# A change to a kernel

A Trainium2 kernel in Tile. Each change is traced through the code before it is run; then its result is given, and at the end why.

## The inputs

From the reference program:

~~~python
D_MODEL = 2048
BATCH = 1
SEQ = 256
DEPTH = 1
N_META = 16
HEAD_DIM = 128
FOX_HEADS = 8
SB_HEADS = 8
FOX_WIDTH = FOX_HEADS * HEAD_DIM
SB_WIDTH = SB_HEADS * HEAD_DIM
D_FF = 5632
Q_BLOCK = 128
RMS_EPS = 1e-6
FFN_RESIDUAL_WEIGHT = 0.5
FORGET_BIAS_INIT = 3.0
IN_SIZES = [FOX_WIDTH, FOX_WIDTH, FOX_WIDTH, FOX_HEADS,
            SB_WIDTH, SB_WIDTH, SB_WIDTH,
            D_MODEL, D_MODEL]
IN_PROJ_WIDTH = sum(IN_SIZES)
IN_SPLIT_POINTS = [int(v) for v in np.cumsum(IN_SIZES)[:-1]]
kernel_name = "hybrid_fox_stickbreak_macaron"
_drawn_inputs = setup_inputs
def setup_inputs(seed: int = 0) -> dict:
    key = jax.random.key(seed)
    ks = jax.random.split(key, 20)
    f32 = jnp.float32
    nrm = lambda k, shape, fan_in: jax.random.normal(k, shape, f32) * (fan_in ** -0.5)
    gain = lambda k, shape: 1.0 + 0.02 * jax.random.normal(k, shape, f32)
    return {
        "x": jax.random.normal(ks[0], (BATCH, SEQ, D_MODEL), f32),
        "meta_tokens": jax.random.normal(ks[1], (N_META, D_MODEL), f32),
        "ffn1_norm": gain(ks[2], (DEPTH, D_MODEL)),
        "ffn1_w_gate": nrm(ks[3], (DEPTH, D_MODEL, D_FF), D_MODEL),
        "ffn1_w_up": nrm(ks[4], (DEPTH, D_MODEL, D_FF), D_MODEL),
        "ffn1_w_down": nrm(ks[5], (DEPTH, D_FF, D_MODEL), D_FF),
        "mix_norm": gain(ks[6], (DEPTH, D_MODEL)),
        "w_in": nrm(ks[7], (DEPTH, D_MODEL, IN_PROJ_WIDTH), D_MODEL),
        "b_forget": FORGET_BIAS_INIT + 0.1 * jax.random.normal(ks[8], (DEPTH, FOX_HEADS), f32),
        "fox_q_norm": gain(ks[9], (DEPTH, FOX_HEADS, HEAD_DIM)),
        "fox_k_norm": gain(ks[10], (DEPTH, FOX_HEADS, HEAD_DIM)),
        "w_branch_fox": nrm(ks[11], (DEPTH, FOX_WIDTH, D_MODEL), FOX_WIDTH),
        "w_branch_sb": nrm(ks[12], (DEPTH, SB_WIDTH, D_MODEL), SB_WIDTH),
        "w_out": nrm(ks[13], (DEPTH, D_MODEL, D_MODEL), D_MODEL),
        "ffn2_norm": gain(ks[14], (DEPTH, D_MODEL)),
        "ffn2_w_gate": nrm(ks[15], (DEPTH, D_MODEL, D_FF), D_MODEL),
        "ffn2_w_up": nrm(ks[16], (DEPTH, D_MODEL, D_FF), D_MODEL),
        "ffn2_w_down": nrm(ks[17], (DEPTH, D_FF, D_MODEL), D_FF),
    }
def setup_inputs(seed=0):
    import zlib
    import numpy as np
    out = dict(_drawn_inputs(seed))
    spreads = {}
    factors = {'ffn1_norm': 6.221,
     'mix_norm': 5.869,
     'b_forget': 19.374,
     'fox_q_norm': 8.0,
     'fox_k_norm': 8.0,
     'ffn2_norm': 7.493}
    for name, (base, spread) in spreads.items():
        noise = np.random.default_rng([zlib.crc32(name.encode()), seed]).standard_normal(out[name].shape)
        drawn = base * np.exp(spread * noise) if base else spread * noise
        out[name] = __import__('jax').numpy.asarray(drawn.astype(out[name].dtype))
    for name, factor in factors.items():
        out[name] = (out[name] * factor).astype(out[name].dtype)
    return out
~~~

## The kernel

This version passes the check below. Parts that the changes do not touch are left out, as marked.

~~~python
from contextlib import ExitStack
import concourse.bass as bass
import concourse.tile as tile
from concourse import mybir
from concourse._compat import with_exitstack
from concourse.masks import make_identity
F32 = mybir.dt.float32
F32R = mybir.dt.float32r
AF = mybir.ActivationFunctionType
ALU = mybir.AluOpType
AX = mybir.AxisListType
PSUM = bass.MemoryType.PSUM
DRAM = bass.MemoryType.DRAM
P = 128
D = 2048
KT = D // P
DFF = 5632
FT = DFF // P
NR = 256
NM = 16
NT = NR + NM
HD = 128
EPS = 1e-6
NEG = -(2.0 ** 100)
SCALE = HD ** -0.5
LN_EXP = "natural_log_exp_and_others"
V_BUFS = 24
SLOT = 1152
RAW_BUFS = 5
SPLIT_BUFS = 3
LOAD_AHEAD = 6
SECOND_AHEAD = 9
SUMS_PACE = 0.94
SUMS_FROM = 20
PRE_BUFS = 9
F_BUFS = 8
SPLIT_AHEAD = 2
class Block:
    def __init__(self, w, row0, kts, col0, cols, rhs, n, evac, by_token=False, before=None, stacked=0):
        self.stacked = stacked
        self.w, self.row0, self.kts, self.col0, self.cols = w, row0, kts, col0, cols
        self.rhs, self.n, self.evac, self.by_token, self.before = rhs, n, evac, by_token, before
@with_exitstack
def hybrid_layer(ctx: ExitStack, tc: tile.TileContext, x, meta_tokens, ffn1_norm, ffn1_w_gate, ffn1_w_up,
                 ffn1_w_down, mix_norm, w_in, b_forget, fox_q_norm, fox_k_norm, w_branch_fox, w_branch_sb,
                 w_out, ffn2_norm, ffn2_w_gate, ffn2_w_up, ffn2_w_down, out):
    nc = tc.nc
    act, dve, pe = nc.scalar, nc.vector, nc.tensor
    out = out[0]
    cp = ctx.enter_context(tc.tile_pool(name="const", bufs=1))
    phases = []
    def phase(title):
        if phases:
            phases.pop().release()
        if title:
            phases.append(tc.alloc_tile_pool(name=title, reuse_waits="tile"))
    vp = ctx.enter_context(tc.tile_pool(name="vals", bufs=V_BUFS))
    wp = ctx.enter_context(tc.tile_pool(name="weights", bufs=SPLIT_BUFS))
    tp = ctx.enter_context(tc.tile_pool(name="temps", bufs=1))
    psp = ctx.enter_context(tc.tile_pool(name="psum", bufs=8, space=PSUM))
    dp = ctx.enter_context(tc.tile_pool(name="scratch", bufs=1, space=DRAM))
    phase("sums")
    uid = [0]
    def name(tag):
        uid[0] += 1
        return f"{tag}_{uid[0]}"
    def slot(shape, dt):
        return vp.tile(shape, dt, tag="v", name=name("v"))
    class Wide:
        def __init__(self):
            t = slot([P, SLOT], F32R)
            a, b = (t[:, c:c + 2 * NT].rearrange("p (m t) -> p m t", m=2) for c in (32, SLOT - 2 * NT))
            self.of = ((a[:, 0, :], a[:, 1, :], a), (b[:, 1, :], b[:, 0, :], b))
    class Even:
        def __init__(self, n):
            t = slot([P, 2, 2, n], F32R)
            self.of = [(t[:, i, 0, :], t[:, i, 1, :], t[:, i, :, :]) for i in range(2)]
            self.tile = t
    def operand(n):
        return Wide() if n == NT else Even(n)
    def temp(shape, dt, tag, bufs=1):
        return tp.tile(shape, dt, tag=tag, name=name(tag), bufs=bufs)
    def ptile(shape, dt, tag, bufs=1):
        return phases[-1].tile(shape, dt, tag=tag, name=name(tag), bufs=bufs)
    def aux():
        return psp.tile([P, 512], F32, tag="ps", name=name("aux"))
    def const(shape, dt, tag):
        return cp.tile(shape, dt, tag=tag, name=tag)
    lanes = {k: [] for k in ("misc", "prep", "attend", "turn")}
    waits = dict.fromkeys(lanes, 0)
    def tick():
        for k, lane in lanes.items():
            if waits[k]:
                waits[k] -= 1
            while lane and not waits[k]:
                try:
                    waits[k] = next(lane[0]) or 1
                except StopIteration:
                    lane.pop(0)
    def drain(*which):
        while any(lanes[k] for k in which):
            tick()
    ident = const([P, P], F32, "ident")
    make_identity(nc, ident)
    ones = const([P, P], F32, "ones")
    nc.gpsimd.memset(ones[:], 1.0)
    eps_c = const([P, 1], F32, "eps")
    nc.gpsimd.memset(eps_c[:], EPS)
    grow = const([64, P], F32, "grow")
    grow1 = const([16, P], F32, "grow1")
    nc.scalar.dma_start(grow1[:], ffn1_norm.rearrange("o (k p) -> (o k) p", p=P))
    for i, g in enumerate((ffn1_norm, mix_norm, ffn2_norm)):
        nc.gpsimd.dma_start(grow[16 * i:16 * i + 16, :], g.rearrange("o (k p) -> (o k) p", p=P))
    nc.gpsimd.dma_start(grow[48:56, :], fox_q_norm[0])
    nc.gpsimd.dma_start(grow[56:64, :], fox_k_norm[0])
    bfg = const([8, 1], F32, "bfg")
    nc.gpsimd.dma_start(bfg[:], b_forget.rearrange("o h -> h o"))
    exps = []
    def tables():
        return tc.keep_in_program_order(act.preload_act_table_set(LN_EXP)).ins
    gcol1 = const([P, 16], F32, "gcol1")
    gcol = const([P, 64], F32, "gcol")
    gq = const([P, 8], F32, "gq")
    def other_constants():
        yield 8
        g_ps = aux()
        pe.transpose(g_ps[:, :64], grow[:], ident[:64, :64])
        dve.tensor_copy(gcol[:], g_ps[:, :64])
        dve.tensor_scalar(gq[:], gcol[:, 48:56], SCALE, None, op0=ALU.mult)
        yield
    ac = {}
    def open_attention():
        phase("attention")
        for n in ("onesr", "urev", "urevm", "negone"):
            ac[n] = ptile([P, P], F32R, n)
        ac["smask"] = ptile([P, 2, NR], F32, "smask")
        ac["pw"] = ptile([P, 2, 384], F32, "pw")
        nc.gpsimd.memset(ac["pw"][:, :, NT:], 0.0)
        lanes["misc"].append(attention_constants())
    def attention_constants():
        tc.keep_in_program_order(dve.tensor_copy(ac["onesr"][:], ones[:]))
        tc.keep_in_program_order(dve.tensor_scalar(ac["negone"][:], ones[:], -1.0, None, op0=ALU.mult))
        nc.gpsimd.memset(ac["smask"][:], 0.0)
        strictly_before(ac["smask"], NEG)
        yield 4
        t = ptile([P, 2, NT], F32, "F3")
        nc.gpsimd.memset(t[:, :, :P], 0.0)
        nc.gpsimd.memset(t[:, 0, :P], -1.0)
        nc.gpsimd.affine_select(t[:, 0, :P], t[:, 0, :P], pattern=[[-1, P]], compare_op=ALU.is_ge,
# ... lines 150 to 161 left out
    def strictly_before(t, fill):
        for i in range(2):
            nc.gpsimd.affine_select(t[:, i, :], t[:, i, :], pattern=[[1, NR]], compare_op=ALU.is_gt,
                                    fill=fill, base=-128 * i, channel_multiplier=-1)
    def split(hi, lo, src):
        act.activation(hi, src, AF.Copy)
        dve.tensor_tensor(lo, src, hi.bitcast(F32), op=ALU.subtract)
    def rsqrt_newton(dst, y, half):
        dve.tensor_tensor(dst, y, y, op=ALU.mult)
        dve.tensor_tensor(dst, dst, half, op=ALU.mult)
        dve.scalar_tensor_tensor(dst, dst, 1.5, y, op0=ALU.add, op1=ALU.mult)
    def split_stacked(hi, lo, src, n, p0):
        act.activation(hi, src, AF.Copy)
        dve.tensor_tensor(lo[:, :n], src[:, :n], hi[:, :n].bitcast(F32), op=ALU.subtract)
        stack(hi[:, n:], src[:, n:], p0)
    def stack(hi, src, p0):
        ps = slice(p0, p0 + 32)
        dve.tensor_tensor(hi[ps], src[ps], hi[ps].bitcast(F32), op=ALU.subtract)
    def copies_of_meta(t, c):
        nc.gpsimd.memset(t[:, c + NM:c + P], 0.0)
        to = t[:, c + 32:c + 96].rearrange("p (a b) -> p a b", a=2)[:, :, :NM]
        nc.gpsimd.tensor_copy(to, t[:, c:c + NM].unsqueeze(1).to_broadcast([P, 2, NM]))
    def pair(t, k):
        return t.of[k % 2][:2]
    class Norm:
        def __init__(self, g0, n, wide=True):
            self.g0, self.n, self.wide = g0, n, wide
            self.parts = []
            self.acc = temp([P, NT], F32, "sqacc")
            self.done, self.then, self.lag = False, None, 11
            self.r = temp([P, NT], F32, "rbc", bufs=2) if wide else None
            self.rtok = temp([P, 2], F32, "rtok", bufs=2)
        def tile_of(self, kt):
            if kt % 2 == 0:
                self.parts.append(operand(self.n))
            return pair(self.parts[kt // 2], kt)
        def add(self, kt, src):
# ... lines 199 to 206 left out
            else:
                s = temp([P, NT], F32, "sq", bufs=2)[:, :self.n]
                act.activation(s, src, AF.Square)
                dve.tensor_tensor(acc, acc, s, op=ALU.add)
# ... lines 211 to 213 left out
        def finish(self):
            if self.wide:
                self.by_feature()
                yield 2
            self.by_token()
            self.done = True
            yield 1
            if self.then:
                yield from self.then()
        def by_token(self):
            ps = aux()
            for i in range(2):
                pe.matmul(ps[:, i:i + 1], self.acc[:, i * P:(i + 1) * P], ones[:, :1], start=True, stop=True)
            half = temp([P, 4], F32, "st", bufs=4)
            y = temp([P, 4], F32, "st", bufs=4)
            dve.tensor_scalar(half[:, :2], ps[:, :2], -0.5 / D, -0.5 * EPS, op0=ALU.mult, op1=ALU.add)
            with tc.issue_after(tables()):
                act.activation(y[:, :2], ps[:, :2], AF.Ln, scale=1.0 / D, bias=eps_c[:])
            act.activation(y[:, :2], y[:, :2], AF.Exp, scale=-0.5)
            rsqrt_newton(self.rtok[:], y[:, :2], half[:, :2])
        def by_feature(self):
            n, ps = self.n, aux()
            pe.matmul(ps[:, :n], ones[:], self.acc[:, :n], start=True, stop=True)
            y = temp([P, NT], F32, "sq", bufs=2)[:, :n]
            half = temp([P, NT], F32, "half")[:, :n]
            with tc.issue_after(tables()):
                act.activation(y, ps[:, :n], AF.Ln, scale=1.0 / D, bias=eps_c[:])
            act.activation(y, y, AF.Exp, scale=-0.5)
            dve.tensor_scalar(half, ps[:, :n], -0.5 / D, -0.5 * EPS, op0=ALU.mult, op1=ALU.add)
            rsqrt_newton(self.r[:, :n], y, half)
        def rhs(self, kt):
            return self.parts[kt // 2].of[kt % 2]
    res = [slot([P, 4, NT], F32) for _ in range(4)]
    def resid(kt):
        return res[kt // 4][:, kt % 4, :]
# ... lines 249 to 257 left out
    def load_x(c):
        t = slot([P, 2, 256], F32)
        q = nc.sync.dma_start(t[:], x[0][:, c * 256:(c + 1) * 256].rearrange("(t p) d -> p t d", p=P))
        xs.append(t)
        return q
    def load_meta(h):
        return nc.sync.dma_start(ms[:, h, :],
                                 meta_tokens[:, h * 1024:(h + 1) * 1024].rearrange("t (k p) -> k t p", p=P))
    def warm_up(n):
        p = aux()
        for i in range(n):
            pe.matmul(p[:, :P], warm, warm, start=True, stop=True)
    def first_gains():
        g_ps = aux()
        pe.transpose(g_ps[:, :16], grow1[:], ident[:16, :16])
        dve.tensor_copy(gcol1[:], g_ps[:, :16])
    def first_meta(p, h):
        pe.transpose(p[:, h * P:(h + 1) * P], ms[:, h, :], ident[:])
        ks = slice(h * KT // 2, (h + 1) * KT // 2)
        t = p[:, :2 * P].rearrange("p (k t) -> p k t", t=NM)[:, ks, :]
        g = gcol1[:][:, ks].unsqueeze(2).to_broadcast([P, KT // 2, NM])
        dve.tensor_tensor(mgain[:, ks, :], t, g, op=ALU.mult)
    def first_transposes(c):
        ps = [aux(), aux()]
        for i in range(2):
            for j in range(2):
                pe.transpose(ps[i][:, j * P:(j + 1) * P], xs[c][:, j, i * P:(i + 1) * P], ident[:])
        return ps
    def first_parts(kt, p):
        hi, lo = norm1.tile_of(kt)
        g = gcol1[:, kt:kt + 1]
        act.activation(hi[:, :NR], p[:, :NR], AF.Copy, scale=g)
        dve.scalar_tensor_tensor(lo[:, :NR], p[:, :NR], g, hi[:, :NR].bitcast(F32), op0=ALU.mult, op1=ALU.subtract)
    def first_meta_parts(c):
        for kt in (2 * c, 2 * c + 1):
            src = mgain[:, kt, :]
            hi, lo = (a[:, NR:] for a in pair(norm1.parts[c], kt))
            act.activation(hi, src, AF.Copy)
            dve.tensor_tensor(lo, src, hi.bitcast(F32), op=ALU.subtract)
    def first_residual(c, ps):
        for i in range(2):
            dve.tensor_copy(resid(2 * c + i)[:, :NR], ps[i][:, :NR])
    def first_norm(c):
        ps = first_transposes(c)
        for i in range(2):
            first_parts(2 * c + i, ps[i])
        first_meta_parts(c)
        split_unit(c)
        first_residual(c, ps)
        for i in {1: (0, 1), 4: (4, 5), 5: (6,), 6: (7,), 7: ()}.get(c, (c,)):
            first_squares(i)
        if c == 2:
            meta_squares()
# ... lines 311 to 314 left out
        ps = first_transposes(0)
# ... lines 316 to 328 left out
    def first_squares(c):
        for j in range(2):
            s = temp([P, 256], F32, "sq", bufs=2)
            act.activation(s[:], xs[c][:, j, :], AF.Square, accum_out=sums[:, j, c:c + 1])
    def meta_squares():
        dve.tensor_reduce(msel, ident[:].rearrange("p (k t) -> p t k", t=NM), axis=AX.X, op=ALU.add)
        for h in range(2):
            s = temp([P, 256], F32, "sq", bufs=2)
            act.activation(s[:, :P], ms[:, h, :], AF.Square, accum_out=msum[:, h:h + 1])
    def first_factors():
        a = temp([P, 4], F32, "st", bufs=4)
        y = temp([P, 4], F32, "st", bufs=4)
        half = temp([P, 4], F32, "st", bufs=4)
        pm = aux()
        for h in range(2):
            pe.matmul(pm[:NM, :1], msel, msum[:, h:h + 1], start=h == 0, stop=h == 1)
        dve.memset(a[:], 1.0)
        dve.tensor_reduce(a[:, 0:2], sums[:, 0:2, :], axis=AX.X, op=ALU.add)
        dve.tensor_copy(a[:NM, 2:3], pm[:NM, :1])
        act.activation(y[:], a[:], AF.Ln, scale=1.0 / D, bias=eps_c[:])
        act.activation(y[:], y[:], AF.Exp, scale=-0.5)
        dve.tensor_scalar(half[:], a[:], -0.5 / D, -0.5 * EPS, op0=ALU.mult, op1=ALU.add)
        rsqrt_newton(a[:], y[:], half[:])
        diag = temp([P, NT], F32, "half")
        for j in range(2):
            dve.tensor_scalar(diag[:, j * P:(j + 1) * P], ident[:], a[:, j:j + 1], None, op0=ALU.mult)
        dve.tensor_scalar(diag[:NM, NR:NT], ident[:NM, :NM], a[:NM, 2:3], None, op0=ALU.mult)
        yield 11
        p = aux()
        pe.matmul(p[:, :NR], ones[:], diag[:, :NR], start=True, stop=True)
        pe.matmul(p[:, NR:NT], ones[:NM, :], diag[:NM, NR:NT], start=True, stop=True)
        dve.tensor_copy(norm1.r[:], p[:, :NT])
        norm1.done = True
        yield 2
    blocks = []
    def turn(u, dest, t0):
        yield 6
        for j0 in range(0, 4, 2):
            p = aux()
            for j in range(2):
                for i in range(2):
                    c = (j0 + j) * P
                    pe.transpose(p[:, (2 * j + i) * P:(2 * j + i + 1) * P], u[:, i, c:c + P], ident[:])
            h = operand(NR)
            split(h.tile[:, :, 0, :], h.tile[:, :, 1, :], p[:].rearrange("p (j t) -> p j t", j=2))
            dest[(t0 + j0) // 2] = h
            yield 2
    def ffn(norm_of, n, wg, wu, wd, parts, down):
        hs = {}
        def gate_up(part, tiles):
            for b0 in range(0, len(tiles), 4):
                sil = {}
                def begin(b0=b0, sil=sil):
                    sil["t"] = slot([P, 4, n], F32)
                def ev_gate(j, ps, sil=sil):
                    s = sil["t"][:, j, :]
                    assert norm_of().done
                    dve.tensor_tensor(s, ps[:, :n], norm_of().r[:, :n], op=ALU.mult)
                    act.activation(s, s, AF.Silu)
                def ev_up(j, ps, b0=b0, sil=sil, part=part):
                    if j % 2 == 0:
                        hs[part, b0 + j] = operand(n)
                    hi, lo = pair(hs[part, b0 + j // 2 * 2], j)
                    s = sil["t"][:, j, :]
                    u = temp([P, NT], F32, "sq", bufs=2)[:, :n]
                    dve.tensor_tensor(u, ps[:, :n], norm_of().r[:, :n], op=ALU.mult)
                    dve.tensor_tensor(u, u, s, op=ALU.mult)
                    split(hi, lo, u)
                rhs = lambda kt: norm_of().rhs(kt)
                col = tiles[b0] * P
                gate_begin = begin
                def ev_gate0(j, ps, begin=gate_begin, ev=ev_gate):
                    if j == 0:
                        begin()
                    ev(j, ps)
                blocks.append(Block(wg, 0, KT, col, 512, rhs, n, ev_gate0))
                blocks.append(Block(wu, 0, KT, col, 512, rhs, n, ev_up))
        t0 = 0
        for part, count in enumerate(parts):
            tiles = list(range(t0, t0 + count))
            gate_up(part, tiles)
            for c in range(4):
                def rhs(kt, part=part):
                    return hs[part, kt // 2 * 2].of[kt % 2]
                blocks.append(Block(wd, t0 * P, count, c * 512, 512, rhs, n,
                                    (lambda j, ps, part=part, c=c: down(part, c, j, ps))))
            t0 += count
    norms = {}
    PARTS = (24, 20)
    def down1(part, c, j, ps):
        kt = 4 * c + j
        r = resid(kt)
        dve.scalar_tensor_tensor(r, ps[:, :NT], 0.5, r, op0=ALU.mult, op1=ALU.add)
        if part == len(PARTS) - 1:
            if kt == 0:
                norms["mix"] = Norm(16, NT)
            norms["mix"].add(kt, r)
    ffn(lambda: norm1, NT, ffn1_w_gate[0], ffn1_w_up[0], ffn1_w_down[0], PARTS, down1)
    wi = w_in[0]
    mix = lambda: norms["mix"]
    mrhs = lambda kt: mix().rhs(kt)
    rreal = lambda: mix().r[:, :NR]
    negc_d = dp.tile([8, NT], F32, tag="negc", name="negc")
    cq = const([P, 2, 8], F32, "cq")
    def ev_forget(j, ps):
        z = ptile([8, NT], F32, "t528", bufs=4)
        a = ptile([8, NT], F32, "t528", bufs=4)
        c = ptile([8, NT], F32, "t528", bufs=4)
        act.activation(a[:], ps[32:40, :NT], AF.Copy)
        dve.tensor_tensor(z[:], a[:], ps[:8, :NT], op=ALU.add)
        dve.tensor_tensor(z[:], z[:], mix().r[:8, :], op=ALU.mult)
        dve.tensor_scalar(z[:], z[:], bfg[:], None, op0=ALU.add)
        act.activation(a[:], z[:], AF.Abs)
        act.activation(a[:], a[:], AF.Exp, scale=-1.0)
        act.activation(a[:], a[:], AF.Ln, bias=1.0)
        dve.scalar_tensor_tensor(z[:], z[:], 0.0, a[:], op0=ALU.min, op1=ALU.subtract)
        dve.tensor_tensor_scan(c[:, NR:], ones[:8, :NM], z[:, NR:], 0.0, op0=ALU.mult, op1=ALU.add)
        for i in range(2):
            s = slice(i * P, (i + 1) * P)
            last = c[:, NT - 1:NT] if i == 0 else c[:, P - 1:P]
            dve.tensor_tensor_scan(c[:, s], ones[:8, :], z[:, s], last, op0=ALU.mult, op1=ALU.add)
        dve.tensor_scalar(a[:], c[:], -1.0, None, op0=ALU.mult)
        nc.gpsimd.dma_start(negc_d[:], a[:])
        lanes["misc"].append(columns(c))
    def columns(c):
        yield 12
        pc = aux()
        for i in range(2):
            pe.transpose(pc[:, i * 8:(i + 1) * 8], c[:, i * P:(i + 1) * P], ident[:8, :8])
        dve.tensor_copy(cq[:].rearrange("p a h -> p (a h)"), pc[:, :16])
    heads = {}
    def fox_evac(which, h0):
        def ev(j, ps):
            if which == "q":
                heads["f", h0 + j] = slot([P, 912], F32)
            t = heads["f", h0 + j]
            if which == "q":
                dve.tensor_tensor(t[:, NT:NT + NR], ps[:, :NR], rreal(), op=ALU.mult)
            elif which == "k":
                dve.tensor_tensor(t[:, :NT], ps[:, :NT], mix().r[:], op=ALU.mult)
            else:
                dve.tensor_tensor(t[:, 528:528 + NT], ps[:, :NT], mix().r[:], op=ALU.mult)
                copies_of_meta(t, 784)
                start_head(fox_prep, fox_attend, h0 + j, t)
        return ev
    def sb_evac(which, h0):
        def ev(j, ps):
            if which == "q":
                heads["s", h0 + j] = slot([P, 1024], F32)
            t = heads["s", h0 + j]
            if which == "q":
                dve.scalar_tensor_tensor(t[:, 384:640], ps[:, :NR], SCALE, rreal(), op0=ALU.mult, op1=ALU.mult)
            elif which == "k":
                dve.tensor_tensor(t[:, :NT], ps[:, :NT], mix().r[:], op=ALU.mult)
                copies_of_meta(t, NR)
            else:
                dve.tensor_tensor(t[:, 640:640 + NT], ps[:, :NT], mix().r[:], op=ALU.mult)
                copies_of_meta(t, 640 + NR)
                start_head(sb_prep, sb_attend, h0 + j, t)
        return ev
    o_slots = {}
    def o_of(kind, h):
        if (kind, h // 2) not in o_slots:
            o_slots[kind, h // 2] = operand(NR)
        return pair(o_slots[kind, h // 2], h)
    def values(v):
        pv = aux()
        for i in range(3):
            pe.transpose(pv[:, i * P:(i + 1) * P], v[:, i * P:(i + 1) * P], ident[:])
        vh = ptile([P, 384], F32R, "vh", bufs=2)
        vl = ptile([P, 384], F32R, "vl", bufs=2)
        split_stacked(vh[:], vl[:], pv[:, :384], 2 * P, 64)
        return vh, vl
    def times_values(kind, h, vh, vl, wh, wl):
        po = aux()
        n = 0
        for i in range(3):
            ks = slice(i * P, (i + 1) * P)
            for a, b in ((vh, wh), (vh, wl), (vl, wh))[:1 if i == 2 else 3]:
                pe.matmul(po[:, :NR], a[:, ks], b[:, i * NR:(i + 1) * NR], start=n == 0, stop=n == 6)
                n += 1
        return po
    def start_head(prep, attend, h, t):
        parts = {}
        lanes["prep"].append(prep(h, t, parts))
        lanes["attend"].append(attend(h, t, parts))
    ready = []
    def room():
        return len(ready) < 2
    def hold(parts):
        while "kq" not in parts or "v" not in parts:
            yield 1
    def fox_prep(h, t, parts):
        while not room():
            yield 1
        ready.append(h)
        nck = ptile([P, 2, NT], F32, "nck", bufs=2)
        nc.gpsimd.dma_start(nck[:, 1, :], negc_d[h:h + 1, :].partition_broadcast(P))
        nc.gpsimd.tensor_copy(nck[:, 0, NR:], nck[:, 1, NR:])
        for i in range(2):
            nc.gpsimd.affine_select(nck[:, i, :NR], nck[:, 1, :NR], pattern=[[-1, NR]], compare_op=ALU.is_ge,
                                    fill=NEG, base=128 * i, channel_multiplier=1)
        parts["nck"] = nck
        kq = t[:, :528]
        sq = ptile([P, 528], F32, "t528", bufs=4)
        act.activation(sq[:], kq, AF.Square)
        yield 1
        sh = ptile([P, 640], F32R, "kqh", bufs=2)
        sl = ptile([P, 640], F32R, "kql", bufs=2)
        split(sh[:, :528], sl[:, :528], sq[:])
        yield 4
        pk, pq = aux(), aux()
        for i, a in enumerate((sh, sl)):
            pe.matmul(pk[:, :NT], ac["onesr"][:], a[:, :NT], start=i == 0, stop=i == 1)
            pe.matmul(pq[:, :NR], ac["onesr"][:], a[:, NT:528], start=i == 0, stop=i == 1)
        y = ptile([P, 528], F32, "t528", bufs=4)
        half = ptile([P, 528], F32, "t528", bufs=4)
        act.activation(y[:, :NT], pk[:, :NT], AF.Ln, scale=1.0 / HD, bias=eps_c[:])
        dve.tensor_scalar(half[:, :NT], pk[:, :NT], -0.5 / HD, -0.5 * EPS, op0=ALU.mult, op1=ALU.add)
        act.activation(y[:, NT:], pq[:, :NR], AF.Ln, scale=1.0 / HD, bias=eps_c[:])
        dve.tensor_scalar(half[:, NT:], pq[:, :NR], -0.5 / HD, -0.5 * EPS, op0=ALU.mult, op1=ALU.add)
        yield 2
        act.activation(y[:], y[:], AF.Exp, scale=-0.5)
        yield 2
        kqn = ptile([P, 528], F32, "t528", bufs=4)
        dve.tensor_tensor(kqn[:], y[:], y[:], op=ALU.mult)
        dve.tensor_tensor(kqn[:], kqn[:], half[:], op=ALU.mult)
        yield 2
        dve.scalar_tensor_tensor(kqn[:], kqn[:], 1.5, y[:], op0=ALU.add, op1=ALU.mult)
        dve.scalar_tensor_tensor(kqn[:, :NT], t[:, :NT], gcol[:, 56 + h:57 + h], kqn[:, :NT],
                                 op0=ALU.mult, op1=ALU.mult)
        dve.scalar_tensor_tensor(kqn[:, NT:], t[:, NT:528], gq[:, h:h + 1], kqn[:, NT:],
                                 op0=ALU.mult, op1=ALU.mult)
        yield 3
        hi = ptile([P, 640], F32R, "kqh", bufs=2)
        lo = ptile([P, 640], F32R, "kql", bufs=2)
        split(hi[:, :528], lo[:, :528], kqn[:])
        yield 3
        parts["v"] = values(t[:, 528:912])
        yield 5
        parts["kq"] = hi, lo
    def fox_attend(h, t, parts):
        pw = ac["pw"]
        yield from hold(parts)
        hi, lo = parts["kq"]
        vh, vl = parts["v"]
        for i in range(2):
            qs = slice(NT + i * P, NT + (i + 1) * P)
            s = aux()
            pe.matmul(s[:, :NT], hi[:, qs], hi[:, :NT], start=True, stop=False)
            pe.matmul(s[:, :NT], hi[:, qs], lo[:, :NT], start=False, stop=False)
            pe.matmul(s[:, :NT], lo[:, qs], hi[:, :NT], start=False, stop=True)
            lg = temp([P, NT], F32, "sq", bufs=2)
            dve.scalar_tensor_tensor(lg[:], parts["nck"][:, i, :], cq[:, i, h:h + 1], s[:, :NT], op0=ALU.add, op1=ALU.add)
            st = temp([P, 4], F32, "st", bufs=4)
            dve.tensor_reduce(st[:, 0:1], lg[:], axis=AX.X, op=ALU.max, negate=True)
            exps.append(act.activation(pw[:, i, :NT], lg[:], AF.Exp, bias=st[:, 0:1], accum_out=st[:, 1:2]))
            yield 2
            dve.reciprocal(st[:, 2:3], st[:, 1:2])
            dve.tensor_scalar(pw[:, i, :NT], pw[:, i, :NT], st[:, 2:3], None, op0=ALU.mult)
            to = pw[:, i, NR + 32:NR + 96].rearrange("p (a b) -> p a b", a=2)[:, :, :NM]
            dve.tensor_copy(to, pw[:, i, NR:NT].unsqueeze(1).to_broadcast([P, 2, NM]))
        yield 7
        pa, pb = aux(), aux()
        wh = ptile([P, 3 * NR], F32R, "R3", bufs=2)
        wl = ptile([P, 3 * NR], F32R, "R3", bufs=2)
        for kt in range(3):
            d = pb if kt == 2 else pa
            for i in range(2):
                c = (kt % 2) * NR + i * P
                pe.transpose(d[:, c:c + P], pw[:, i, kt * P:(kt + 1) * P], ident[:])
        split(wh[:, :512], wl[:, :512], pa[:])
        act.activation(wh[:, 512:], pb[:, :NR], AF.Copy)
        stack(wh[:, 512:], pb[:, :NR], 32)
        yield 7
        po = times_values("f", h, vh, vl, wh, wl)
        oh, ol = o_of("f", h)
        split(oh, ol, po[:, :NR])
        ready.remove(h)
    def sb_prep(h, t, parts):
        while not room():
            yield 1
        ready.append(h)
        hi = ptile([P, 640], F32R, "kqh", bufs=2)
        lo = ptile([P, 640], F32R, "kql", bufs=2)
        split(hi[:], lo[:], t[:, :640])
        yield 4
        parts["v"] = values(t[:, 640:1024])
        yield 4
        parts["kq"] = hi, lo
    def sb_attend(h, t, parts):
        yield from hold(parts)
        hi, lo = parts["kq"]
        vh, vl = parts["v"]
        za, zb = aux(), aux()
        def mm(o, a, b, start=False, stop=False):
            pe.matmul(o, a, b, start=start, stop=stop, skip_group_check=True)
        q = slice(384, 640)
        for kt in range(3):
            ks = slice(kt * P, (kt + 1) * P)
            o = zb[:, :NR] if kt == 2 else za[:, kt * NR:(kt + 1) * NR]
# ... lines 630 to 667 left out
        wh = ptile([P, 3 * NR], F32R, "R3", bufs=2)
# ... lines 669 to 676 left out
    def gate_evac(kind, c):
        def ev(i, ps):
            if i == 0:
                gates[kind, c] = slot([P, 2, 512], F32)
            dve.tensor_scalar(gates[kind, c][:, i, :], ps[:], mix().rtok[:, i:i + 1], None, op0=ALU.mult)
        return ev
    merged = {}
    def branch_evac(kind, c):
        def ev(i, ps):
            g = gates[kind, c]
            dve.tensor_tensor(g[:, i, :], g[:, i, :], ps[:], op=ALU.mult)
            if kind == "s":
                dve.tensor_tensor(g[:, i, :], g[:, i, :], gates["f", c][:, i, :], op=ALU.add)
                if i == 1:
                    lanes["turn"].append(turn(g, merged, 4 * c))
        return ev
    def out_evac(c):
        def ev(j, ps):
            kt = 4 * c + j
            r = resid(kt)
            dve.tensor_tensor(r[:, :NR], r[:, :NR], ps[:, :NR], op=ALU.add)
            if kt == 0:
                norms["ffn2"] = Norm(32, NR)
                norms["ffn2"].then, norms["ffn2"].lag = normal_forms, 4
            norms["ffn2"].add(kt, r)
        return ev
    def open_gates(kind):
        drain("prep", "attend")
        def sigmoids():
            for c in range(4):
                g = gates[kind, c]
                with tc.issue_after(exps[-1].ins):
                    act.activation(g[:], g[:], AF.Sigmoid)
                yield 10
            if kind == "f":
                tables()
        lanes["misc"].append(sigmoids())
        if kind == "s":
            phase("second half-step")
            nc.gpsimd.memset(ptile([P, 48], F32, "shift")[:], 0.0)
    def branch_rhs(kind):
        return lambda kt: o_slots[kind, kt // 2].of[kt % 2]
    def merged_rhs(kt):
        return merged[kt // 2].of[kt % 2]
    for g in range(2):
        blocks.append(Block(wi, 0, KT, g * 512, 512, mrhs, NR, fox_evac("q", 4 * g)))
# ... lines 723 to 743 left out
    SEVENS = (2, 3, 4, 5, 6, 7, 8, 9, 10)
    PART = (3, 2, 2, 2, 1, 1)
    acc = {}
    forms = {}
    def residual_by_token():
        for c in range(4):
            acc[c] = slot([P, 2, 512], F32)
            for i in range(2):
                ps = aux()
                for j in range(4):
                    pe.transpose(ps[:, j * P:(j + 1) * P], resid(4 * c + j)[:, i * P:(i + 1) * P], ident[:])
                act.activation(acc[c][:, i, :], ps[:], AF.Copy)
                yield 1
# ... lines 757 to 768 left out
        def x(i, k, c):
            return res[2 * k + c][:, :, i * P:(i + 1) * P]
        def pool():
            return fslot if len(forms) < 4 else slot
        def plain(n, i, k):
            f = pool()
            hi, lo = forms[n] = f([P, 8, P], F32R), f([P, 8, P], F32R)
            for c in range(2):
                split(hi[:, 4 * c:4 * c + 4, :], lo[:, 4 * c:4 * c + 4, :], x(i, k, c))
                yield 2
        def summed(n, t, a, b, op):
            f = pool()
            hi, lo = forms[n] = f([P, 8, P], F32R), f([P, 8, P], F32R)
            for c in range(2):
                cs = slice(4 * c, 4 * c + 4)
                dve.tensor_tensor(t[:, cs, :], a(c), b(c), op=op)
                yield 1
                split(hi[:, cs, :], lo[:, cs, :], t[:, cs, :])
                yield 2
# ... lines 788 to 800 left out
    free = {"g0": False}
    def fslot(shape, dt):
        return ptile(shape, dt, "f", F_BUFS)
    def down2(last, c, i, ps):
        a = acc[c][:, i, :]
        w = 256 if last and c == 3 else 512
        for k in range(0, 512, w):
            ks = slice(k, k + w)
            dve.scalar_tensor_tensor(a[:, ks], ps[:, ks], 0.5, a[:, ks], op0=ALU.mult, op1=ALU.add)
            if last:
                q = nc.sync if k else nc.scalar
                q.dma_start(out[i * P:(i + 1) * P, c * 512 + k:c * 512 + k + w], a[:, ks])
# ... lines 813 to 816 left out
        def ev_gate(i, ps):
            if i == 0:
                u["t"] = slot([P, 2, 512], F32)
            assert norms["ffn2"].done
            act.activation(u["t"][:, i, :], ps[:], AF.Silu, scale=factor(i))
        def ev_up(i, ps):
            s = u["t"][:, i, :]
            if g == 0:
                dve.scalar_tensor_tensor(s, ps[:], factor(i), s, op0=ALU.mult, op1=ALU.mult)
                free["g0"] = i == 1
            else:
                dve.tensor_tensor(s, ps[:], s, op=ALU.mult)
            if i == 1:
                lanes["turn"].append(turn(u["t"], hs2, 4 * g))
        def rhs(kt):
            if g == 0:
                return norms["ffn2"].rhs(kt)
            return [[forms[f"a{i + 1}{kt // 8 + 1}"][m][:, kt % 8, :] for i in range(2)] for m in range(2)]
        return [Block(w[0], 0, KT, g * 512, 512, rhs, NR, ev, True)
                for w, ev in ((ffn2_w_gate, ev_gate), (ffn2_w_up, ev_up))]
    def down_blocks(t0, count, last):
        return [Block(ffn2_w_down[0], t0 * P, count, c * 512, 512,
                      lambda kt: hs2[(t0 + kt) // 2].of[kt % 2], NR,
                      lambda i, ps, c=c: down2(last, c, i, ps), True) for c in range(4)]
    class Group:
        ORDER = ([("p1", u) for u in range(4)] + [("p5", u) for u in range(4)]
                 + [(p, u) for u in range(4) for p in ("p6", "p2", "p4")]
                 + [("p3", u) for u in range(4)] + [("p7", u) for u in range(4)])
        FORM = {"p1": "a11", "p2": "a12", "p3": "s4", "p4": "a22", "p5": "s1", "p6": "s2", "p7": "s3"}
        BANK = {"p1": "a", "p6": "a", "p7": "a", "p5": "c", "p3": "c", "p2": "b", "p4": "d"}
        SUM = {"p5": 0, "p7": 1, "p6": 2}
        def __init__(self, g):
            self.g, self.banks, self.t, self.sums = g, {}, {}, {}
        def source(self, p, u):
            if p in self.SUM:
                return self.sums[self.SUM[p], u][:].rearrange("p (k c) -> p k c", k=2)
            w, half = {"p1": (ffn2_w_gate, 0), "p2": (ffn2_w_gate, 1), "p3": (ffn2_w_up, 1)}[p]
            return weights_of(w[0], half, u, self.g)
        def products(self, p, u, wh, wl):
            k = self.BANK[p]
            if k not in self.banks:
                self.banks[k] = psp.tile([P, 512], F32, tag="ps", name=name("acc"))
# ... lines 859 to 861 left out
            for i in range(2):
                kt = 2 * u + i
                for m, (a, b) in enumerate(((xh, wh), (xh, wl), (xl, wh))):
                    pe.matmul(ps[:], a[:, kt, :], b[:, i, :], start=fresh and kt == 0 and m == 0,
                              stop=kt == 7 and m == 2, skip_group_check=True)
            if u == 3:
                getattr(self, p)(ps)
        def p1(self, ps):
            self.gate, self.up = slot([P, 2, 512], F32), slot([P, 2, 512], F32)
            act.activation(self.gate[:, 0, :], ps[:], AF.Copy)
        def p5(self, ps):
            act.activation(self.up[:, 1, :], ps[:], AF.Copy)
        def p6(self, ps):
            act.activation(self.up[:, 0, :], ps[:], AF.Copy)
        def p2(self, ps):
            t = self.gate[:, 0, :]
            dve.tensor_tensor(t, t, ps[:], op=ALU.add)
            act.activation(t, t, AF.Silu)
        def p4(self, ps):
            act.activation(self.gate[:, 1, :], ps[:], AF.Copy)
        def p3(self, ps):
            t = self.up[:, 0, :]
            dve.tensor_tensor(t, t, ps[:], op=ALU.add)
            dve.tensor_tensor(t, t, self.gate[:, 0, :], op=ALU.mult)
        def p7(self, ps):
            t, s = self.up[:, 1, :], self.gate[:, 1, :]
            dve.tensor_tensor(s, ps[:], s, op=ALU.subtract)
            act.activation(s, s, AF.Silu)
            dve.tensor_tensor(t, t, ps[:], op=ALU.add)
            dve.tensor_tensor(t, t, s, op=ALU.mult)
            lanes["turn"].append(turn(self.up, hs2, 4 * self.g))
    def weights_of(w, half, u, g):
        r = (8 * half + 2 * u) * P
        return w[r:r + 2 * P, g * 512:(g + 1) * 512].rearrange("(k p) c -> p k c", p=P)
    groups = {g: Group(g) for g in SEVENS}
    def weight_sums():
        last = None
        def store(group, u, ts, i):
            d = dp.tile([P, 1024], F32, tag=f"sum{group.g}_{i}_{u}", name=f"sum{group.g}_{i}_{u}")
            nc.sync.dma_start(d[:], ts[i][:].rearrange("p k c -> p (k c)"))
            group.sums[i, u] = d
        def add(ts, i):
            t1, t3, t2 = ts
            if i == 0:
                dve.tensor_tensor(t1[:], t3[:], t1[:], op=ALU.subtract)
            elif i == 1:
                dve.tensor_tensor(t3[:], t2[:], t3[:], op=ALU.subtract)
            else:
                dve.tensor_tensor(t2[:], t2[:], t1[:], op=ALU.subtract)
        work = [(group, u) for group in groups.values() for u in range(4)]
        for group, u in work + [(None, 0)]:
            ts = []
            for i, (w, half) in enumerate(((ffn2_w_gate, 0), (ffn2_w_up, 0), (ffn2_w_up, 1))):
                if group:
                    t = ptile([P, 2, 512], F32, "pre", PRE_BUFS)
                    with tc.issue_after(newest[0]):
                        nc.sync.dma_start(t[:], weights_of(w[0], half, u, group.g))
                    ts.append(t)
                if last and i:
                    add(last[2], i)
                yield
            for i in range(3):
                if last:
                    store(*last, i)
                if group and i == 2:
                    add(ts, 0)
                yield
            last = (group, u, ts) if group else None
    ahead_sums = weight_sums()
    def units_of(bs):
        return [(b, k0, 1024 // b.cols) for b in bs for k0 in range(0, b.kts, 1024 // b.cols)]
    units = units_of(blocks)
    second = len(units)
    mixer = next(u for u, (b, _, _) in enumerate(units) if b.w is wi)
    units += units_of(plain_group(0))
    seven = [(groups[g], p, u) for g in sorted(groups) for p, u in Group.ORDER]
    starts = [4 * sum(PART[:i]) for i in range(len(PART))]
    down = [down_blocks(t0, 4 * n, t0 + 4 * n == FT) for t0, n in zip(starts, PART)]
    eight = [plain_group(1), *down]
    eight = [u for bs in eight for u in units_of(bs)]
    for g, p, u in seven:
        units.append((g, p, u))
        if p == "p2" or p in ("p5", "p3") and u % 2 or p in ("p1", "p7") and u == 1:
            units.append(eight.pop(0))
    units += eight
    raws, halves, banks, newest = {}, {}, {}, []
    def raw_tile(shape):
        if loaded >= second and loaded % 8 >= RAW_BUFS:
            return ptile(shape, F32, "raw", 8 - RAW_BUFS)
        return wp.tile(shape, F32, tag="raw", name=name("raw"), bufs=RAW_BUFS)
    def load(u):
        b, k0, n = units[u]
        if isinstance(b, Group):
            if k0 != "p4":
                t = raw_tile([P, 2, 512])
                nc.sync.dma_start(t[:], b.source(k0, n))
                raws[u] = t
            return
        t = raw_tile([P, n, b.cols])
        rows = slice(b.row0 + k0 * P, b.row0 + (k0 + n) * P)
        q = nc.sync.dma_start(t[:], b.w[rows, b.col0:b.col0 + b.cols].rearrange("(k p) c -> p k c", p=P))
        newest[:] = [q.ins]
        raws[u] = t
    def split_unit(u):
        b, k0, n = units[u]
        if isinstance(b, Group):
            wh, wl = (wp.tile([P, 2, 512], F32R, tag=t, name=name(t)) for t in ("wh", "wl"))
            raw = b.t.pop(k0) if k0 == "p4" else raws.pop(u)
            act.activation(wh[:], raw[:], AF.Copy)
            if k0 == "p6":
                b.t["p4"] = raw
            elif k0 == "p2":
                t = b.t["p4"]
                dve.tensor_tensor(t[:], t[:], raw[:], op=ALU.subtract)
            dve.tensor_tensor(wl[:], raw[:], wh[:].bitcast(F32), op=ALU.subtract)
            halves[u] = (wh, wl)
            return
        wh = wp.tile([P, n, b.cols], F32R, tag="wh", name=name("wh"))
        if b.stacked:
            raw, s = raws.pop(u), b.stacked
            act.activation(wh[:], raw[:], AF.Copy)
            dve.tensor_tensor(wh[:, :, 32:32 + s], raw[:, :, :s], wh[:, :, :s].bitcast(F32), op=ALU.subtract)
            halves[u] = (wh, None)
            return
        wl = wp.tile([P, n, b.cols], F32R, tag="wl", name=name("wl"))
        split(wh[:], wl[:], raws.pop(u)[:])
        halves[u] = (wh, wl)
    def split_half(u, i):
        b, k0, n = units[u]
        if i == 0:
            halves[u] = tuple(wp.tile([P, n, b.cols], F32R, tag=t, name=name(t)) for t in ("wh", "wl"))
        wh, wl = halves[u]
        split(wh[:, i, :], wl[:, i, :], raws[u][:, i, :])
    def first_products(i):
        b, wh, wl = blocks[0], *halves[0]
        if i == 0:
            banks[b] = [psp.tile([P, 512], F32, tag="ps", name=name("acc")) for _ in range(4)]
        x = b.rhs(i)
        for w, m in ((wh, 0), (wh, 1), (wl, 0)):
            for j in range(4):
                pe.matmul(banks[b][j][:, :NT], w[:, i, j * P:(j + 1) * P], x[m],
                          start=i == 0 and w is wh and m == 0, stop=False)
    def products(u):
        b, k0, n = units[u]
        wh, wl = halves.pop(u)
        if isinstance(b, Group):
            b.products(k0, n, wh, wl)
            tick()
            return
        outs = 2 if b.by_token else b.cols // P
        if k0 == 0:
            if b.before:
                b.before()
            banks[b] = [psp.tile([P, 512], F32, tag="ps", name=name("acc")) for _ in range(outs)]
        wide = not b.by_token and b.n == NR
        for j in range(outs):
            ps = banks[b][j]
            cs = slice(j * P, (j + 1) * P)
            if wide:
                xs_of = [b.rhs(k0 + i) for i in range(n)]
                for i, x in enumerate(xs_of):
                    pe.matmul(ps[:].rearrange("p (a t) -> p a t", a=2), wh[:, i, cs], x[2][:, :, :NR],
                              start=k0 + i == 0, stop=False, skip_group_check=True)
                for i, x in enumerate(xs_of):
                    pe.matmul(ps[:, :NR], wl[:, i, cs], x[0][:, :NR], start=False, stop=k0 + i == b.kts - 1,
                              skip_group_check=True)
            for i in range(0 if wide else n):
# ... lines 1029 to 1038 left out
                for m, (o, a, c) in enumerate(terms):
                    pe.matmul(o, a, c, start=first and m == 0, stop=last and m == len(terms) - 1)
            if wide and k0 + n == b.kts:
                t = temp([P, NR], F32, "sum", bufs=2)
                act.activation(t[:], ps[:, NR:2 * NR], AF.Copy)
# ... lines 1044 to 1052 left out
        if k0 + n == b.kts:
            del banks[b]
    loaded = done = 0
    held = []
    sums_due = 0.0
    def first_block():
        while held:
            evac, j, ps = held.pop(0)
            evac(j, ps)
            yield 1
    def ahead(u):
        nonlocal loaded, done, sums_due
        if SUMS_FROM <= u < mixer - 2:
            sums_due += SUMS_PACE
            while sums_due >= 1:
                sums_due -= 1
                next(ahead_sums, None)
        while loaded < min(len(units), u + (LOAD_AHEAD if u < second else SECOND_AHEAD)):
            load(loaded)
            loaded += 1
        while done < min(len(units), u + 1 + SPLIT_AHEAD):
            split_unit(done)
            done += 1
    def load_first():
        b, k0, n = units[0]
        t = wp.tile([P, n, b.cols], F32, tag="raw", name=name("raw"), bufs=RAW_BUFS)
        for k in range(n):
            nc.scalar.dma_start(t[:, k, :], b.w[k * P:(k + 1) * P, :b.cols])
        raws[0] = t
# ... lines 1082 to 1086 left out
    for c in range(1, KT // 2):
        with tc.issue_after(meta.ins):
            load_x(c)
            load(c)
    loaded = KT // 2
    with tc.manual_schedule(engines={act.engine, dve.engine}):
        act.preload_act_table_set(LN_EXP)
# ... lines 1094 to 1108 left out
    assert not any(lanes.values())
    assert next(ahead_sums, None) is None and not any(g.t for g in groups.values())
    phase(None)
_INS = ['x', 'meta_tokens', 'ffn1_norm', 'ffn1_w_gate', 'ffn1_w_up', 'ffn1_w_down', 'mix_norm', 'w_in',
        'b_forget', 'fox_q_norm', 'fox_k_norm', 'w_branch_fox', 'w_branch_sb', 'w_out', 'ffn2_norm',
        'ffn2_w_gate', 'ffn2_w_up', 'ffn2_w_down']
_OUTS = [((1, 256, 2048), 'float32')]
def kernel(**inputs):
# ... lines 1117 to 1123 left out
    for name in _INS:
        a = _np.ascontiguousarray(inputs[name])
        arrays[f"in_{name}_dram"] = a
        args.append(nc.dram_tensor(f"in_{name}_dram", a.shape, _mybir.dt.from_np(a.dtype), kind="ExternalInput").ap())
    for i, (shape, dtype) in enumerate(_OUTS):
        dt = _mybir.dt.from_np(_np.dtype(dtype))
        args.append(nc.dram_tensor(f"out_{i}_dram", shape, dt, kind="ExternalOutput").ap())
# ... lines 1131 to 1136 left out
~~~

## The check

Each version is built for the chip and then run in the instruction-level simulator with its race detector on. The run must end, and the outputs must be finite and agree with the reference within bounds. A version can fail by a data race, a semaphore race, a deadlock, NaN or inf, wrong values, a read of memory that it has not written, or a refusal by the build. The simulator fills memory that was never written with NaN and refuses most reads of bytes that still belong to an earlier tile. Tile gives a tile its slot at its first write; tiles of one tag take their slots in the order in which the code first writes them, while other ready work may be reordered; a deadlock over slots is found when the kernel is built. The race detector takes semaphore waits and drains, with what follows from them, as order. Queue order serves between TensorE's matmuls and transposes, except in the row-tile case below; on another engine it does not order a compute instruction's write after an earlier compute instruction's read, whatever the distance. It also counts as data races, when nothing orders them, two engines on one PSUM bank and 32-partition quadrant, reads included; two matmuls from different row tiles of one tiling mode into one bank and quadrant; and two Pool instructions in which different Q7 cores both read or both write the same 16 partitions, the cores being counted from each operand's start partition. A wait on an engine's compute instruction covers its earlier compute instructions. Most reads of SBUF or PSUM bytes last written under another tensor's name are refused, padding included.

## Change 1, to the kernel above

~~~diff
--- before.py
+++ after.py
@@ -24,9 +24,10 @@
 NEG = -(2.0 ** 100)
 SCALE = HD ** -0.5
 LN_EXP = "natural_log_exp_and_others"
-V_BUFS = 24
-SLOT = 1152
-RAW_BUFS = 5
+V_BUFS = 23
+SLOT = 1280
+RAW_BUFS = 4
+RAWS = 6
 SPLIT_BUFS = 3
 LOAD_AHEAD = 6
 SECOND_AHEAD = 9
@@ -69,8 +70,8 @@
     class Wide:
         def __init__(self):
             t = slot([P, SLOT], F32R)
-            a, b = (t[:, c:c + 2 * NT].rearrange("p (m t) -> p m t", m=2) for c in (32, SLOT - 2 * NT))
-            self.of = ((a[:, 0, :], a[:, 1, :], a), (b[:, 1, :], b[:, 0, :], b))
+            t = t[:].rearrange("p (i m c) -> p i m c", i=2, m=2)[:, :, :, :NT]
+            self.of = [(t[:, i, 0, :], t[:, i, 1, :], t[:, i, :, :]) for i in range(2)]
     class Even:
         def __init__(self, n):
             t = slot([P, 2, 2, n], F32R)
@@ -431,9 +432,9 @@
     negc_d = dp.tile([8, NT], F32, tag="negc", name="negc")
     cq = const([P, 2, 8], F32, "cq")
     def ev_forget(j, ps):
-        z = ptile([8, NT], F32, "t528", bufs=4)
-        a = ptile([8, NT], F32, "t528", bufs=4)
-        c = ptile([8, NT], F32, "t528", bufs=4)
+        z = ptile([8, NT], F32, "t528", bufs=3)
+        a = ptile([8, NT], F32, "t528", bufs=3)
+        c = ptile([8, NT], F32, "t528", bufs=3)
         act.activation(a[:], ps[32:40, :NT], AF.Copy)
         dve.tensor_tensor(z[:], a[:], ps[:8, :NT], op=ALU.add)
         dve.tensor_tensor(z[:], z[:], mix().r[:8, :], op=ALU.mult)
@@ -522,7 +523,7 @@
         while not room():
             yield 1
         ready.append(h)
-        nck = ptile([P, 2, NT], F32, "nck", bufs=2)
+        nck = ptile([P, 2, NT], F32, "nck", bufs=1)
         nc.gpsimd.dma_start(nck[:, 1, :], negc_d[h:h + 1, :].partition_broadcast(P))
         nc.gpsimd.tensor_copy(nck[:, 0, NR:], nck[:, 1, NR:])
         for i in range(2):
@@ -530,7 +531,7 @@
                                     fill=NEG, base=128 * i, channel_multiplier=1)
         parts["nck"] = nck
         kq = t[:, :528]
-        sq = ptile([P, 528], F32, "t528", bufs=4)
+        sq = ptile([P, 528], F32, "t528", bufs=3)
         act.activation(sq[:], kq, AF.Square)
         yield 1
         sh = ptile([P, 640], F32R, "kqh", bufs=2)
@@ -541,8 +542,8 @@
         for i, a in enumerate((sh, sl)):
             pe.matmul(pk[:, :NT], ac["onesr"][:], a[:, :NT], start=i == 0, stop=i == 1)
             pe.matmul(pq[:, :NR], ac["onesr"][:], a[:, NT:528], start=i == 0, stop=i == 1)
-        y = ptile([P, 528], F32, "t528", bufs=4)
-        half = ptile([P, 528], F32, "t528", bufs=4)
+        y = ptile([P, 528], F32, "t528", bufs=3)
+        half = ptile([P, 528], F32, "t528", bufs=3)
         act.activation(y[:, :NT], pk[:, :NT], AF.Ln, scale=1.0 / HD, bias=eps_c[:])
         dve.tensor_scalar(half[:, :NT], pk[:, :NT], -0.5 / HD, -0.5 * EPS, op0=ALU.mult, op1=ALU.add)
         act.activation(y[:, NT:], pq[:, :NR], AF.Ln, scale=1.0 / HD, bias=eps_c[:])
@@ -550,7 +551,7 @@
         yield 2
         act.activation(y[:], y[:], AF.Exp, scale=-0.5)
         yield 2
-        kqn = ptile([P, 528], F32, "t528", bufs=4)
+        kqn = ptile([P, 528], F32, "t528", bufs=3)
         dve.tensor_tensor(kqn[:], y[:], y[:], op=ALU.mult)
         dve.tensor_tensor(kqn[:], kqn[:], half[:], op=ALU.mult)
         yield 2
@@ -946,8 +947,8 @@
     units += eight
     raws, halves, banks, newest = {}, {}, {}, []
     def raw_tile(shape):
-        if loaded >= second and loaded % 8 >= RAW_BUFS:
-            return ptile(shape, F32, "raw", 8 - RAW_BUFS)
+        if loaded >= second and loaded % RAWS >= RAW_BUFS:
+            return ptile(shape, F32, "raw", RAWS - RAW_BUFS)
         return wp.tile(shape, F32, tag="raw", name=name("raw"), bufs=RAW_BUFS)
     def load(u):
         b, k0, n = units[u]
~~~

### Trace

1. The hunks, in order.
 - Constants: `V_BUFS` 24 to 23, `SLOT` 1152 to 1280, `RAW_BUFS` 5 to 4, new `RAWS = 6`. These touch pool "vals" tag "v" and pool "weights" tag "raw".
 - `Wide`: a `[P, 1280]` F32R tile viewed as `(i m c)` with c = 320, cut to NT = 272.
 - `ev_forget`: z, a, c in tag "t528" with 3 buffers.
 - `fox_prep`: "nck" goes from 2 buffers to 1.
 - `fox_prep`: sq, y, half, kqn in "t528" with 3 buffers.
 - `raw_tile`: period 8 becomes `RAWS` = 6, so the phase pool's "raw" has 2 buffers instead of 3.

2. `Wide` shapes. 2·2·320 = 1280 words, the whole tile. `of[0]` has hi at columns 0 to 271 and lo at 320 to 591; `of[1]` has hi at 640 to 911 and lo at 960 to 1231. These ranges are disjoint, and each starts at a multiple of 4 bytes, so the F32R operands meet the element-alignment rule.

3. Does anything rely on the old swapped order, `(b[:, 1, :], b[:, 0, :], b)`? In the wide branch of `products`, `x[2][:, :, :NR]` feeds the two 256-column halves of a bank, then `wl` times `x[0]` goes to `ps[:, :NR]`. Previously an odd kt put lo in the first half and hi in the second; now every kt puts hi first. `act.activation(t[:], ps[:, NR:2 * NR], AF.Copy)` takes the second half out, and the rest of the addition is among the omitted lines. The hi and lo terms are all summands of one product, and `Even` already uses this order. The pattern is `[320, 2], [1, 256]` along the partition, 512 output columns, one bank. The padding columns 272 to 319 are named by no printed reader. The view closes.

4. Space in the "sums" phase, where the growth is largest, in bytes per partition: "v" 23·5120 = 117760; "raw" 4·4096 = 16384; "wh" and "wl" 6·4096 = 24576; "pre" 9·4096 = 36864; temps about 8768; printed constants about 2528. The printed total is 206880 of about 212,800, leaving about 5,900. The tiles of lines 249 to 257 are not printed, so the full total cannot be formed. The other phases change by 7168 − 4096 − 2112 − 2176 = −1216 (attention) and 7168 − 4096 − 4096 = −1024 (second half-step). No refusal follows.

5. Slots of "v": who holds them during the first FFN? `res = [slot([P, 4, NT], F32) for _ in range(4)]` holds 4. `first_residual` writes them, `down1` reads them, and they stay in use to the second half-step. `norm1.tile_of` appends one `operand` per even kt; kt runs over 16, so there are 8 `Wide` tiles, one slot each. `norm1.rhs(kt)` is read by every gate and up block of both parts, so none of the 8 is released before part 1's last up block. Standing total: 4 + 8 = 12.

6. Slots taken by part 0 of `ffn`. `PARTS = (24, 20)`. `gate_up` steps b0 = 0, 4, …, 20, six groups. In `ev_up`, `if j % 2 == 0: hs[part, b0 + j] = operand(n)` makes two `Wide` tiles per group.
 - First group: hs[0,0] and hs[0,2], total 14, plus one `sil` tile.
 - Third group (b0 = 8): six hs tiles so far, total 18, plus `sil`.
 - After the fifth group (b0 = 16): ten hs tiles, total 22.
 - Sixth group: `sil["t"]` from `begin()` takes slot 23; hs[0,20] and hs[0,22] are still to come, a standing need of 24.

7. Can an hs tile be released before the twelfth is written? Its readers are the four down blocks of part 0, c = 0 to 3, each with `count` = 24 k-tiles read through `hs[part, kt // 2 * 2].of[kt % 2]`. hs[0,0] is thus read last by block c = 3. Each block takes four "ps" tiles and the pool has 8, first written in code order. Block c = 2 cannot get its banks until c = 0's are evacuated, and c = 0 is not finished until kt = 20 to 23 have been multiplied, which needs hs[0,20] and hs[0,22]. Block c = 3 comes later still. So no reordering of PE work frees an hs tile early.

8. Can the count of 24 be reconciled with the passing constant? With 24 slots, group six has 22 + `sil` = 23, hs[0,20] takes the 24th, and hs[0,22] needs `sil` released. The last reads of `sil` are `dve.tensor_tensor(u, u, s, op=ALU.mult)` for j = 2 and 3; their u tiles use the two "sq" buffers, free once the splits of j = 0 and 1 are done. Those multiplies need no new "v" slot and may go ahead of the j = 2 split. `sil` is then released and the twelfth tile takes its slot: 4 + 8 + 12 = 24 exactly.

9. With 23 slots, the same trip. `sil` takes slot 23. The j = 0 split needs hs[0,20], and no slot is free. Could `sil` go first? Its j = 0 and j = 1 reads put u in both "sq" buffers, and both u tiles wait for splits into hs[0,20]. The u for j = 2 needs a third "sq" buffer, so the j = 2 and j = 3 reads of `sil` cannot run. `sil` is not released, hs[0,20] gets no slot, and the cycle closes. Even without the "sq" limit, releasing `sil` would give one slot for two remaining tiles: 24 standing tiles against 23 slots. The start-up tiles `xs` in the same tag are dead by then and give nothing back.

10. "nck" with one buffer: head B's broadcast waits for head A's `lg` reads, which need nothing that B produces. This orders work without a cycle.

11. "t528" with three: sq is last read by the split before the matmuls, so kqn can take its slot while y and half live. In `ev_forget`, c is freed by `columns`, which waits for no later "t528" tile. No cycle.

12. "raw" with period 6: 4 + 2 buffers. The p6 tile kept as `b.t["p4"]` is dropped at p4, two group units after p6. `SECOND_AHEAD` = 9 loads exceed six buffers, so loads wait for splits that do not depend on them. No fault found.

13. Weighing: the new `Wide` view, the smaller attention tags and the raw rotation close on the printed lines. The slot count does not: the first FFN's part 0 needs 24 simultaneous "v" tiles and the pool has 23, on every schedule. The expectation is that the build finds a deadlock over slots at hs[0,20], before anything runs.

Verdict before the run: it deadlocks (chance of passing: 4 in 100).

### Result

The version deadlocked.

~~~text
DeadlockException: Deadlock detected!
Tile v_487_3618 (needed by I-3622, InstActivation from kernel.py::168) is waiting for a slot of tag 'v' of pool 'vals' (bufs=23); all of that tag's slots are held by v_136_854, v_139_877, v_1_97, v_205_1392, v_208_1415, v_276_1949, v_279_1972, v_2_98, v_31_169, v_346_2505, v_349_2528, v_3_99, v_40_215, v_417_3062, v_420_3085, v_455_3346, v_49_256, v_4_100, v_58_310, v_65_359, v_74_412, v_81_461, v_93_529.
Tile sq_491_3642 (needed by I-3643, InstTensorTensor from kernel.py::395) is waiting for a slot of tag 'sq' of pool 'temps' (bufs=2); all of that tag's slots are held by sq_488_3619, sq_489_3630.
Tile wh_537_4022 (needed by I-4024, InstActivation from kernel.py::168) is waiting for a slot of tag 'wh' of pool 'weights' (bufs=3); all of that tag's slots are held by wh_526_3924, wh_530_3957, wh_534_3990.
Tile acc_544_4064 (needed by I-4078, InstMatmult from kernel.py::1041) is waiting for a slot of tag 'ps' of pool 'psum' (bufs=8); all of that tag's slots are held by acc_461_3383, acc_462_3384, acc_496_3667, acc_497_3668, acc_498_3669, acc_499_3670, acc_542_4062, acc_543_4063.
Tile raw_539_4056 (needed by I-4057, InstDMACopy from kernel.py::963) is waiting for a slot of tag 'raw' of pool 'weights' (bufs=4); all of that tag's slots are held by raw_525_3922, raw_529_3955, raw_533_3988, raw_536_4020.
If the tiles on a line above must be live at the same time, raise bufs= for their tag or give some of them another tag.
  line 1132, in kernel: with _tile.TileContext(nc) as tc:
~~~

## Trying a fix

Step 9 found it: `v_487_3618` is hs[0,20], waiting in `split` on all 23 "v" slots; `sq_491_3642` waits behind both "sq" tiles. `V_BUFS = 23` needs 24. At `SLOT = 1280` that leaves about 800 printed bytes in the "sums" phase and none in the attention phase; 1152 still divides into four equal pieces of 288.

~~~diff
--- before.py
+++ after.py
@@ -25,6 +25,6 @@
 SCALE = HD ** -0.5
 LN_EXP = "natural_log_exp_and_others"
-V_BUFS = 23
-SLOT = 1280
+V_BUFS = 24
+SLOT = 1152
 RAW_BUFS = 4
 RAWS = 6
~~~

Twenty-four slots hold the 4 residual, 8 norm and 12 hs tiles, as step 8 counts. Pitch 288 holds 272 columns, and 1152 words exceed the largest other printed slot, 1088. Tag "v" returns to 110592 bytes while the other tags stay smaller, so space should fit. The risk is a later cycle that the first hid, over three "t528", one "nck" or six raw buffers; on printed lines none closes, so passing is likely. Chance of passing: 83 in 100.

The patched version passed the check.

The run confirms that 24 slots of 1152 words close the deadlock and that it hid no second fault; the patched version was not run on a chip. The patch cures it, giving up the 23 wider slots. The uniform `Wide` order stays, at pitch 288. Restoring `SLOT` guards space that the attention phase needs; 24 slots at 1280 were never run.

## Why change 1 failed

The rule is that a tile waits until a slot of its tag is released, so a tag needs as many slots as tiles that must be live together. The message itself shows such waits. Before the change, `V_BUFS = 24` was exactly enough: once the twelve hidden tiles of part 0 were standing, nothing was left over.

On a chip. The build stops while the instructions are being ordered, so no program exists and nothing reaches a chip.

The trace in hindsight. The forecast was right, and step 9 decided it. Steps 6 and 8, with their count of 24 and their account of why 24 slots just suffice, hold up on a recount and agree with the patched version's pass. Step 3 leaned on left-out lines for the final addition, and step 4 left its total open, so its "No refusal follows" stayed unproved for the "sums" phase. The patched version settles, for the check, the new `Wide` order at pitch 288, "nck" with one buffer, "t528" with three and the raw rotation. It does not settle the space at `SLOT = 1280`, which it no longer uses.

To carry over. When a change lowers the buffer count of a tag shared by long-lived tiles, count the tiles that must be live together at the widest phase (here residual, norm parts and one part's hidden tiles) and check whether short-lived holders such as `sil` can be released before the last of them is written.
